# GLA head output moved to a token-major layout, with row-wise RMS statistics on ScalarE and transposes back to value-major

A Trainium2 kernel in raw Bass, reviewed for correctness before it was run.

## The reference

~~~python
import jax, jax.numpy as jnp
from jax import lax
import numpy as np
D_MODEL = 1024
BATCH = 1
SEQ = 128
DEPTH = 1
DEC_BATCH = 1
DEC_SEQ = 256
PAST_LEN = 128
GRID_W = 64
D_CONV = 512
CONV_W = 3
N_GLA_HEADS = 4
HEAD_DK = 128
HEAD_DV = 128
D_GLA_K = N_GLA_HEADS * HEAD_DK
D_GLA_V = N_GLA_HEADS * HEAD_DV
GLA_RANK = 16
GLA_GATE_NORM = 16.0
GLA_CHUNK = 64
N_EXPERTS = 64
TOP_K = 8
D_EXPERT = 256
D_SHARED = 256
ROUTED_SCALE = 2.5
EPS = 1e-6
SPLIT_SIZES = (D_CONV, D_CONV, D_CONV, D_GLA_K, D_GLA_K, D_GLA_V, D_GLA_V, GLA_RANK, GLA_RANK, D_MODEL, D_MODEL)
D_IN_PROJ = sum(SPLIT_SIZES)
kernel_name = "hybrid_diffusion_conv_gla_moe_step"
def rmsnorm(x, w):
    x32 = x.astype(jnp.float32)
    y = x32 * lax.rsqrt(jnp.mean(x32 * x32, axis=-1, keepdims=True) + EPS)
    return y.astype(x.dtype) * w
def conv3_rows(u, conv_w, conv_b, rows, row_len):
    bsz, l, ch = u.shape
    r = u.reshape(bsz, rows, row_len, ch)
    p = jnp.pad(r, ((0, 0), (0, 0), (1, 1), (0, 0)))
    y = (conv_w[0] * p[:, :, 0:row_len] + conv_w[1] * p[:, :, 1:row_len + 1]
         + conv_w[2] * p[:, :, 2:row_len + 2] + conv_b)
    return y.reshape(bsz, l, ch)
def gla_chunked(q, k, v, log_a, s0):
    bsz, nh, l, dk = q.shape
    dv = v.shape[-1]
    c = GLA_CHUNK
    n = l // c
    f32 = jnp.float32
    q = q.astype(f32).reshape(bsz, nh, n, c, dk)
    k = k.astype(f32).reshape(bsz, nh, n, c, dk)
    v = v.astype(f32).reshape(bsz, nh, n, c, dv)
    bcum = jnp.cumsum(log_a.astype(f32).reshape(bsz, nh, n, c, dk), axis=3)
    mask = jnp.tril(jnp.ones((c, c), dtype=bool))
    diff = bcum[:, :, :, :, None, :] - bcum[:, :, :, None, :, :]
    decay = jnp.exp(jnp.where(mask[:, :, None], diff, -jnp.inf))
    scores = jnp.sum(q[:, :, :, :, None, :] * k[:, :, :, None, :, :] * decay, axis=-1)
    o_intra = jnp.einsum('bhnij,bhnje->bhnie', scores, v)
    b_last = bcum[:, :, :, -1, :]
    k_tail = k * jnp.exp(b_last[:, :, :, None, :] - bcum)
    u = jnp.einsum('bhncd,bhnce->bhnde', k_tail, v)
    a_chunk = jnp.exp(b_last)
    def step(s, inp):
        a, uu = inp
        return a[..., None] * s + uu, s
    s_final, s_starts = lax.scan(step, s0.astype(f32),
                                 (jnp.moveaxis(a_chunk, 2, 0), jnp.moveaxis(u, 2, 0)))
    s_starts = jnp.moveaxis(s_starts, 0, 2)
    o_inter = jnp.einsum('bhncd,bhnde->bhnce', q * jnp.exp(bcum), s_starts)
    o = (o_intra + o_inter).reshape(bsz, nh, l, dv)
    return o, s_final
def to_heads(t, hd):
    bsz, l, _ = t.shape
    return t.reshape(bsz, l, N_GLA_HEADS, hd).transpose(0, 2, 1, 3)
def gla_mixer(q, k, v, g_out, lr_f, lr_b, w_decay, b_decay, gla_norm_w, s0_f, s0_b):
    bsz, l, _ = q.shape
    qh = to_heads(q, HEAD_DK) * (HEAD_DK ** -0.5)
    kh = to_heads(k, HEAD_DK)
    vh = to_heads(v, HEAD_DV)
    la_f = to_heads(jax.nn.log_sigmoid((lr_f @ w_decay[0] + b_decay[0]).astype(jnp.float32)) / GLA_GATE_NORM, HEAD_DK)
    la_b = to_heads(jax.nn.log_sigmoid((lr_b @ w_decay[1] + b_decay[1]).astype(jnp.float32)) / GLA_GATE_NORM, HEAD_DK)
    o_f, s_f = gla_chunked(qh, kh, vh, la_f, s0_f)
    flip = lambda t: jnp.flip(t, axis=2)
    o_b, s_b = gla_chunked(flip(qh), flip(kh), flip(vh), flip(la_b), s0_b)
    o = o_f + flip(o_b)
    o = o * lax.rsqrt(jnp.mean(o * o, axis=-1, keepdims=True) + EPS)
    o = o.astype(q.dtype) * gla_norm_w[None, :, None, :]
    o = o.transpose(0, 2, 1, 3).reshape(bsz, l, D_GLA_V)
    return o * jax.nn.silu(g_out), s_f.astype(q.dtype), s_b.astype(q.dtype)
def moe(h, w_router, b_router, w_gate_e, w_up_e, w_down_e, w_gate_s, w_up_s, w_down_s):
    bsz, l, d = h.shape
    t = h.reshape(bsz * l, d)
    scores = jax.nn.sigmoid((t @ w_router).astype(jnp.float32))
    _, idx = lax.top_k(scores + b_router.astype(jnp.float32), TOP_K)
    sel = jnp.take_along_axis(scores, idx, axis=-1)
    wts = sel / jnp.sum(sel, axis=-1, keepdims=True) * ROUTED_SCALE
    combine = jnp.sum(jax.nn.one_hot(idx, N_EXPERTS, dtype=jnp.float32) * wts[..., None], axis=1)
    hg = jnp.einsum('td,edf->tef', t, w_gate_e)
    hu = jnp.einsum('td,edf->tef', t, w_up_e)
    act = jax.nn.silu(hg) * hu * combine[..., None].astype(t.dtype)
    routed = jnp.einsum('tef,efd->td', act, w_down_e)
    shared = (jax.nn.silu(t @ w_gate_s) * (t @ w_up_s)) @ w_down_s
    return (routed + shared).reshape(bsz, l, d)
def trunk_layer(x, cond, rows, row_len, s0_f, s0_b, p):
    (w_mod, b_mod, norm1_w, w_in, conv_w, conv_b, w_decay, b_decay, gla_norm_w,
     w_br_conv, w_br_gla, w_out, norm2_w, w_router, b_router,
     w_gate_e, w_up_e, w_down_e, w_gate_s, w_up_s, w_down_s) = p
    mod = (jax.nn.silu(cond) @ w_mod + b_mod)[:, None, :]
    sh1, sc1, g1, sh2, sc2, g2 = jnp.split(mod, 6, axis=-1)
    h = rmsnorm(x, norm1_w) * (1 + sc1) + sh1
    points = np.cumsum(SPLIT_SIZES)[:-1].tolist()
    (u_in, gate_b, gate_c, q, k, v, g_out, lr_f, lr_b,
     gate_br_conv, gate_br_gla) = jnp.split(h @ w_in, points, axis=-1)
    y_conv = gate_b * conv3_rows(gate_c * u_in, conv_w, conv_b, rows, row_len)
    y_gla, s_f, s_b = gla_mixer(q, k, v, g_out, lr_f, lr_b, w_decay, b_decay, gla_norm_w, s0_f, s0_b)
    merged = (jax.nn.sigmoid(gate_br_conv) * (y_conv @ w_br_conv)
              + jax.nn.sigmoid(gate_br_gla) * (y_gla @ w_br_gla))
    x = x + g1 * (merged @ w_out)
    h2 = rmsnorm(x, norm2_w) * (1 + sc2) + sh2
    x = x + g2 * moe(h2, w_router, b_router, w_gate_e, w_up_e, w_down_e, w_gate_s, w_up_s, w_down_s)
    return x, s_f, s_b
def setup_inputs(seed: int = 0) -> dict:
    key = jax.random.key(seed)
    ks = jax.random.split(key, 32)
    nrm = lambda i, shape, s: jax.random.normal(ks[i], shape, jnp.float32) * s
    L = DEPTH
    return {
        "x_prompt": nrm(0, (BATCH, SEQ, D_MODEL), 1.0),
        "x_sample": nrm(1, (DEC_BATCH, DEC_SEQ, D_MODEL), 1.0),
        "state_gla": nrm(2, (DEC_BATCH, DEPTH, 2, N_GLA_HEADS, HEAD_DK, HEAD_DV), 0.5),
        "c": nrm(3, (DEC_BATCH, D_MODEL), 1.0),
        "c_ctx": nrm(4, (D_MODEL,), 1.0),
        "w_mod": nrm(5, (L, D_MODEL, 6 * D_MODEL), 0.5 * D_MODEL ** -0.5),
        "b_mod": nrm(6, (L, 6 * D_MODEL), 0.02),
        "norm1_w": 1.0 + nrm(7, (L, D_MODEL), 0.02),
        "w_in": nrm(8, (L, D_MODEL, D_IN_PROJ), D_MODEL ** -0.5),
        "conv_w": nrm(9, (L, CONV_W, D_CONV), CONV_W ** -0.5),
        "conv_b": nrm(10, (L, D_CONV), 0.02),
        "w_decay": nrm(11, (L, 2, GLA_RANK, D_GLA_K), GLA_RANK ** -0.5),
        "b_decay": nrm(12, (L, 2, D_GLA_K), 0.1),
        "gla_norm_w": 1.0 + nrm(13, (L, N_GLA_HEADS, HEAD_DV), 0.02),
        "w_br_conv": nrm(14, (L, D_CONV, D_MODEL), D_CONV ** -0.5),
        "w_br_gla": nrm(15, (L, D_GLA_V, D_MODEL), D_GLA_V ** -0.5),
        "w_out": nrm(16, (L, D_MODEL, D_MODEL), D_MODEL ** -0.5),
        "norm2_w": 1.0 + nrm(17, (L, D_MODEL), 0.02),
        "w_router": nrm(18, (L, D_MODEL, N_EXPERTS), D_MODEL ** -0.5),
        "b_router": nrm(19, (L, N_EXPERTS), 0.01),
        "w_gate_e": nrm(20, (L, N_EXPERTS, D_MODEL, D_EXPERT), D_MODEL ** -0.5),
        "w_up_e": nrm(21, (L, N_EXPERTS, D_MODEL, D_EXPERT), D_MODEL ** -0.5),
        "w_down_e": nrm(22, (L, N_EXPERTS, D_EXPERT, D_MODEL), D_EXPERT ** -0.5),
        "w_gate_s": nrm(23, (L, D_MODEL, D_SHARED), D_MODEL ** -0.5),
        "w_up_s": nrm(24, (L, D_MODEL, D_SHARED), D_MODEL ** -0.5),
        "w_down_s": nrm(25, (L, D_SHARED, D_MODEL), D_SHARED ** -0.5),
        "final_norm_w": 1.0 + nrm(26, (D_MODEL,), 0.02),
    }
def reference(x_prompt, x_sample, state_gla, c, c_ctx, w_mod, b_mod, norm1_w, w_in, conv_w, conv_b,
              w_decay, b_decay, gla_norm_w, w_br_conv, w_br_gla, w_out, norm2_w, w_router, b_router,
              w_gate_e, w_up_e, w_down_e, w_gate_s, w_up_s, w_down_s, final_norm_w):
    y_p = x_prompt
    y_s = x_sample
    ctx_len = x_prompt.shape[1]
    rows = x_sample.shape[1] // GRID_W
    s_zero = jnp.zeros((x_prompt.shape[0], N_GLA_HEADS, HEAD_DK, HEAD_DV), x_prompt.dtype)
    ctx_cond = c_ctx[None, :]
    new_states = []
    for l in range(DEPTH):
        p = (w_mod[l], b_mod[l], norm1_w[l], w_in[l], conv_w[l], conv_b[l], w_decay[l], b_decay[l],
             gla_norm_w[l], w_br_conv[l], w_br_gla[l], w_out[l], norm2_w[l], w_router[l], b_router[l],
             w_gate_e[l], w_up_e[l], w_down_e[l], w_gate_s[l], w_up_s[l], w_down_s[l])
        y_p, s_f, s_b = trunk_layer(y_p, ctx_cond, 1, ctx_len, s_zero, s_zero, p)
        new_states.append(jnp.stack([s_f, s_b], axis=1))
        y_s, _, _ = trunk_layer(y_s, c, rows, GRID_W, state_gla[:, l, 0], state_gla[:, l, 1], p)
    new_state_gla = jnp.stack(new_states, axis=1)
    y_prompt = rmsnorm(y_p, final_norm_w)
    y_sample = rmsnorm(y_s, final_norm_w)
    return (y_prompt, y_sample, new_state_gla)
_drawn_inputs = setup_inputs
def setup_inputs(seed=0):
    import zlib
    import numpy as np
    out = dict(_drawn_inputs(seed))
    spreads = {}
    factors = {'state_gla': 7.984,
     'conv_b': 21.588,
     'gla_norm_w': 17.115,
     'final_norm_w': 21.423,
     'norm2_w': 4.194}
    for name, (base, spread) in spreads.items():
        noise = np.random.default_rng([zlib.crc32(name.encode()), seed]).standard_normal(out[name].shape)
        drawn = base * np.exp(spread * noise) if base else spread * noise
        out[name] = __import__('jax').numpy.asarray(drawn.astype(out[name].dtype))
    for name, factor in factors.items():
        out[name] = (out[name] * factor).astype(out[name].dtype)
    return out
~~~

## The kernel before

This version passed the check below.

Parts that the change does not touch are left out, as marked.

~~~python
from contextlib import ExitStack
import concourse.bass as bass
from concourse import mybir
F32 = mybir.dt.float32
BF16 = mybir.dt.bfloat16
I32 = mybir.dt.int32
U8 = mybir.dt.uint8
ALU = mybir.AluOpType
ACT = mybir.ActivationFunctionType
AX = mybir.AxisListType
P = 128
D = 1024
KT = D // P
CTX = 128
LAT = 256
TOK = CTX + LAT
NT = TOK // P
SEQ_OF = [0, 1, 1]
ROWS = 128
GRID = 64
DC = 512
CT = DC // P
NH = 4
CHUNK = 64
NCH = TOK // CHUNK
RANK = 16
GATE_NORM = 16.0
NE = 64
TOPK = 8
DE = 256
ROUTED_SCALE = 2.5
EPS = 1e-6
CLAMP = 80.0 * GATE_NORM
C_U, C_GB, C_GC, C_Q, C_K, C_V, C_GO, C_LR = (512 * i for i in range(8))
C_GBC = C_LR + 2 * RANK
C_GBG = C_GBC + D
UNITS = 5
UNIT = 2048
NXS = 6
FAR = 8192.0
FIXED = 2
PRIOR = 65536.0
BIG, MIDDLE = FIXED + 8, FIXED + 22
# ... lines 44 to 56 left out
QUADS = plan_quads()
NQ = len(QUADS)
ON_CHIP = [15, 19, 23, 27, 31, 34]
NARROW = NE - FIXED - (MIDDLE - BIG)
ADDED = NQ - 2
ON_PE = [[], [4, 5], [8, 9]]
assert all(len(quad) == 2 for quad in QUADS[NQ - 3:])
SCAN = {0: [0, 1, 2, 3, 4, 5], 1: [1, 0, 5, 4, 3, 2]}
LAST = {0: CHUNK - 1, 1: 0}
MID = {0: CHUNK // 2 - 1, 1: CHUNK // 2}
def mods_after(unit):
    places = [("k", 0), ("k", 1), ("q", 0), ("q", 1), ("v", 1), ("go", 0), ("go", 1), ("gbc", 0),
              ("gbc", 3), ("gbc", 3), ("gbg", 0), ("gbg", 0), ("gbg", 1), ("gbg", 1), ("gbg", 2), ("gbg", 2)]
    return [("mod", 1 + n // KT, n % KT) for n, place in enumerate(places) if place == unit]
def plan_units():
    units = [("mod", 0, k) for k in range(KT)]
    for name in ("u", "gc", "gb", "k", "q", "v", "go"):
        for i in range(2):
            units += [(name, i)]
            units += mods_after((name, i))
    for name in ("gbc", "gbg"):
        for i in range(4):
            units += [(name, i)]
# ... lines 80 to 83 left out
def plan_jobs():
    jobs = [("mod", 0), ("cols",)] + [("xT", k) for k in range(4)] + [("modT",)]
    jobs += [("xT", k) for k in range(6, KT)]
    jobs += [("lrp",), ("u", 0), ("lr",), ("u", 1)] + [("z", 0, h) for h in range(NH)]
    jobs += [("u", 2)] + [("z", 1, h) for h in range(NH)] + [("u", 3)]
    for name in ("gc", "gb", "k", "q"):
        jobs += [(name, c) for c in range(CT)]
    jobs += [("v", t) for t in range(NT)]
    jobs += [("go", c) for c in range(CT)]
    jobs += [("kt", d, h) for d in range(2) for h in range(NH)]
    jobs += [("mod", 1)]
    jobs += [("sc", d, 0) for d in range(2)]
    for h in range(NH):
        jobs += [("up", d, h, i) for d in range(2) for i in range(2)]
        jobs += [("gbc", h), ("o", h)]
        if h + 1 < NH:
            jobs += [("sc", d, h + 1) for d in range(2)]
        if h:
            jobs += [("ss", h - 1)]
    jobs += [("ss", NH - 1)]
    jobs += [("gbc", n) for n in range(NH, KT)]
    jobs += [("gbg", n) for n in range(6)] + [("mod", 2)] + [("gbg", n) for n in range(6, KT)]
    for n in range(KT):
        jobs += [("mc", n), ("mg", n)]
    for t in range(NT):
        jobs += [("out", i, t) for i in range(2)]
        if t:
            jobs += [("hT", t - 1, i) for i in range(2)] + [("r", t - 1)]
    jobs += [("sgu", 0)] + [("hT", NT - 1, i) for i in range(2)] + [("r", NT - 1)]
    jobs += [("cnt",), ("pos",)]
    jobs += [("order",), ("sgu", 1), ("sgu", 2), ("ranks",)]
    jobs += [("shT", t) for t in range(NT)]
    jobs += [("sy", t, i) for t in range(NT) for i in range(2)]
    return jobs
def program(nc, x_prompt, x_sample, state_gla, c, c_ctx, w_mod, b_mod, norm1_w, w_in, conv_w, conv_b,
            w_decay, b_decay, gla_norm_w, w_br_conv, w_br_gla, w_out, norm2_w, w_router, b_router,
            w_gate_e, w_up_e, w_down_e, w_gate_s, w_up_s, w_down_s, final_norm_w,
            y_prompt, y_sample, new_state):
    units = plan_units()
    unit_at = {u: n for n, u in enumerate(units)}
    jobs = plan_jobs()
    bank_of = {("xT", 4): 6, ("xT", 5): 7}
    turn_of = {("xT", 4): 0, ("xT", 5): 0}
    taken = [0] * 6 + [1] * 2
    apart = [("mod", 1), ("mod", 2)]
    in_turn = [j for j in jobs if j not in apart]
    early, late = in_turn.index(("go", CT - 1)) + 1, in_turn.index(("sgu", 0))
    late_bank = [7, 0, 1] + [2 + n % 5 for n in range(len(in_turn) - late - 3 - 2 * NT)] + [3, 4, 5, 6, 3, 4]
    for n, j in enumerate(in_turn):
        bank_of[j] = n % 6 if n < early else (n - early) % 8 if n < late else late_bank[n - late]
    for j, after in zip(apart, (("kt", 1, 1), ("gbg", 1))):
        bank_of[j] = bank_of[after]
    for j in jobs:
        turn_of[j] = taken[bank_of[j]]
        taken[bank_of[j]] += 1
    h2_dram = nc.dram_tensor("h2_rows", [TOK, D], F32).ap()
    mods_dram = nc.dram_tensor("mod_rows_out", [4, 2, D], F32).ap()
    rows_dram = nc.dram_tensor("expert_rows", [TOK * TOPK, D], F32).ap()
    with ExitStack() as ctx:
        def sem(name):
            return ctx.enter_context(nc.semaphore(name))
        SIZE = 53200
        arena = ctx.enter_context(nc.sbuf_tensor("arena", [P, SIZE], F32))
        banks = [ctx.enter_context(nc.psum_tensor(f"bank{i}", [P, 512], F32)) for i in range(8)]
# ... lines 148 to 171 left out
        gb_sb = at(a_mix + 1536 + CT * conv_rows, CT, TOK)
        kT = at(a_mix, NH, TOK)
        qT = at(a_mix + 1536, NH, TOK)
        v_sb = at(a_mix + 3072, NT, DC)
        merged = at(a_mix, KT, TOK)
        a_conv = take(1536)
        y_conv = at(a_conv, CT, TOK)
        junk = at(a_conv, D)
        a_gla = take(1536)
        y_gla = at(a_gla, NH, TOK)
        tmp = at(a_gla, 2, 512)
        a_rms = take(1536)
        rms_o = at(a_rms, NH, TOK)
        x1n = at(a_rms, D)
        a_sq = take(768)
        squares = at(a_sq, 2, TOK)
        scale2_rows = at(a_sq, 2, D)
        shift2_rows = at(a_sq + 2 * D, 2, D)
        conv_acc = at(take(conv_rows), conv_rows)
        a_s0 = take(1024)
        state0 = at(a_s0, 2 * NH, P)
        new_st = at(take(1024), 2 * NH, P)
        a_st = take(4 * TOK)
        masked = at(a_st, 2, TOK)
        take(4 * 3 * UNIT - top[0])
        expert_w = at(0, NXS, 3 * UNIT)
        a_decay = take(3072)
        zz = at(a_decay, 2, NH, TOK)
# ... lines 200 to 215 left out
        cond_cols = at(a_cum, KT, 32)
        cum = at(a_cum, 2, NH, TOK)
        x1 = at(a_cum, NT, D)
        a_h2 = take(3072)
# ... lines 220 to 255 left out
        restart = at(take(TOK), TOK)
        mask = [arena[:, a:a + TOK // 4].bitcast(U8) for a in (take(TOK // 4), take(TOK // 4))]
        strips = at(take(P), P)
        take(P)
        rows_in = at(take(P), P)
        chosen_row = at(take(4), 2, 2)
        take(28)
        modT = at(take(96), 4, 4, 2)
        cols = at(take(44), 44)
        scale1 = at(take(16), KT, 2)
        scond = at(take(16), 2, KT)
        total = at(take(24), 24)
        a_last = at(take(48), 2, 24)
        router_b = at(take(NE), NE)
        x_T = at(a_z, KT, P)
        act_e = at(a_z + 1024, DE)
        actT_e = at(a_z + 1280, DE)
        qv = at(a_z + 1536, 2, 2, NT, 4)
        order_i = at(a_z + 1584, NE).bitcast(I32)
        wt = at(a_z + 1648, 4)
        rows_i = at(a_z + 1652, 4, 2).bitcast(I32)
        count_row = at(a_z + 1664, NE)
        room = at(a_z + 1728, NE)
        token_of = at(a_z + 1792, 2)
        assert a_z + 1794 <= top[0]
# ... lines 281 to 291 left out
        before = arena[:, a_before:top[0]].bitcast(BF16)
        ones_b = arena[:, take(64):top[0]].bitcast(BF16)
        chosen_b = arena[:, take(96):top[0]].bitcast(BF16).rearrange("p (t e) -> p t e", t=NT)
        deal = {128: at(a_before, 128), 96: at(a_before + 128, 96), 64: at(a_iota, 64), 32: at(a_iota + 64, 32)}
        ident = at(take(P), P)
        ones = at(take(P), P)
        stat = at(take(16), 16)
        stat2 = at(take(16), 16)
        sem_names = ("mods_stored mods_spread sum_chain no_rows_ready rows_zeroed token_no_ready places_ready first_tile_summed spilled tile_folded cond_in cond_zeroed strips_ready shared_in chosen_ready perm_ready order_ready vals_ready tokens_ready moe_done norm_w_in rows_in routed_ready final_sq final_sqrt final_ready mean_ready low_summed ssil_ready state_done out_done zeroed scale_ready norm2_in small_in x_in state_in wd_in lr_in mod_b_in router_in x_again_in "
                     "act_chain dve_chain pool_chain mod_unit_used mod_unit_added mods_added "
                     "consts cond_ready sumsq xn_ready mod_ready rstd_ready "
                     "abs_ready log_ready cum_ready last_ready exp_ready fac_ready conv_done "
                     "sq_ready ro_ready sqrt_ready gla_ready merged_ready x1_ready "
                     "x1_sq x1_sqrt h2_ready h2_out").split()
        S = {n: sem(n) for n in sem_names}
        unit_in = [sem(f"unit_in{i}") for i in range(UNITS)]
        bank_full = [sem(f"bank_full{i}") for i in range(8)]
        bank_free = [sem(f"bank_free{i}") for i in range(8)]
        def bank(job):
            return banks[bank_of[job]]
        def full(eng, job):
            eng.wait_ge(bank_full[bank_of[job]], turn_of[job] + 1)
        def last_in(b):
            return [j for j in jobs if bank_of[j] == b][-1]
        def drained(eng, job):
            eng.wait_ge(bank_free[bank_of[job]], turn_of[job] + 1)
        def free(ins, job):
            ins.then_inc(bank_free[bank_of[job]], 1)
        w_in0, w_mod0 = w_in[0], w_mod[0]
        w_in_col = {"u": C_U, "gb": C_GB, "gc": C_GC, "q": C_Q, "k": C_K, "v": C_V, "go": C_GO,
                    "gbc": C_GBC, "gbg": C_GBG}
        def last_job(u):
            if u[0] == "mod":
# ... lines 325 to 350 left out
        def unit_arrived(eng, u):
            n = unit_at[u]
            eng.wait_ge(unit_in[n % UNITS], 16 * (n // UNITS + 1))
        def add_modulation(eng, g, k, link):
            u = ("mod", g, k)
            unit_arrived(eng, u)
# ... lines 357 to 374 left out
        X = []
# ... lines 376 to 556 left out
        def pool_experts(pool, link):
            x = X[0]
            bound["gather"] = pool.to_reg(TOK - 1)
            bound["scatter"] = pool.to_reg(TOK * TOPK - 1)
            pool.wait_ge(S["gla_ready"], 1)
            full(pool, ("mod", 2))
            link(pool.memset(no_rows, 0.0))
# ... lines 564 to 883 left out
        def vector_part_a(dve, link):
# ... lines 885 to 981 left out
            for d in range(2):
                b = chunks(cum, d)
                last = b[:, :, LAST[d]:LAST[d] + 1].to_broadcast([P, 24, CHUNK])
                mid = b[:, :, MID[d]:MID[d] + 1].to_broadcast([P, 24, CHUNK])
                dve.tensor_copy(a_last[:, d, :], b[:, :, LAST[d]])
                dve.tensor_tensor(chunks(tail_f, d), last, b, ALU.subtract)
# ... lines 988 to 1009 left out
            for d in range(2):
                for n, f in enumerate((tail_f, key_f, qry_f, cum)):
                    if d == 0 and n % 2 == 0:
                        for k in (n, n + 1):
                            add_modulation(dve, 1, k, link)
                    dve.wait_ge(S["exp_ready"], 4 * d + n + 1)
                    src, job = (kT, ("k", NH - 1)) if n < 2 else (qT, ("q", NH - 1))
                    drained(dve, job)
                    dve.tensor_tensor(f[:, d], f[:, d], src, ALU.mult).then_inc(S["fac_ready"], 1)
            for k in range(4, KT):
                add_modulation(dve, 1, k, link)
            mod_bias(1)
            dve.wait_ge(S["state_in"], 16)
            def norms(h):
                job = ("ss", h)
                full(dve, job)
                ins = dve.tensor_scalar(rms_o[:, h, :], bank(job)[:, 0:TOK], 1.0 / P, EPS, ALU.mult, ALU.add)
                free(ins, job)
                drained(dve, job)
            for h in range(NH):
                for d in range(2):
                    job = ("sc", d, h)
                    full(dve, job)
                    if h >= 2:
                        full(dve, ("o", h - 2))
                    ins = dve.copy_predicated(masked[:, h % 2, :], mask[d], bank(job)[:, 0:TOK])
                    if d == 0:
                        free(ins, job)
                        drained(dve, job)
                link(ins)
                both = masked[:, h % 2, :].rearrange("p (t i) -> p t i", t=NT)
                free(dve.scalar_tensor_tensor(out=both, in0=ident.unsqueeze(1).to_broadcast([P, NT, P]), scalar=1.0,
                                              in1=both, op0=ALU.add, op1=ALU.mult), ("sc", 1, h))
                for d in range(2):
                    scan, w = SCAN[d], 4 * d + h
                    up = [bank(("up", d, h, ch % 2))[:, P * (ch // 2):P * (ch // 2) + P] for ch in scan]
                    decay = [a_last[:, d, NCH * h + ch:NCH * h + ch + 1] for ch in scan]
                    for i in range(2):
                        full(dve, ("up", d, h, i))
                    link(dve.tensor_copy(states[:, w, 0, :], up[0]))
                    def step(out, old, n):
                        return dve.scalar_tensor_tensor(out=out, in0=old, scalar=decay[n], in1=up[n],
                                                        op0=ALU.mult, op1=ALU.add)
                    link(step(new_st[:, w, :], states[:, w, 0, :], 1))
                    link(step(states[:, w, 1, :], state0[:, w, :], 2))
                    for n in (3, 4):
                        job = ("up", d, h, scan[n] % 2)
                        free(step(states[:, w, n - 1, :], states[:, w, n - 2, :], n), job)
                        drained(dve, job)
                job = ("o", h)
                full(dve, job)
                dve.wait_ge(S["sq_ready"], h + 1)
                drained(dve, ("go", h))
                ins = dve.scalar_tensor_tensor(out=y_gla[:, h, :], in0=bank(job)[:, 0:TOK], scalar=cols[:, 32 + h:33 + h],
                                               in1=y_gla[:, h, :], op0=ALU.mult, op1=ALU.mult)
                free(ins, job)
                drained(dve, job)
                if h:
                    norms(h - 1)
            dve.sem_inc(S["state_done"], 1)
            norms(NH - 1)
            dve.sem_inc(S["ro_ready"], 1)
            dve.wait_ge(S["sqrt_ready"], 1)
            link(dve.reciprocal(rms_o, rms_o))
            link(dve.tensor_tensor(y_gla, y_gla, rms_o, ALU.mult))
            dve.sem_inc(S["gla_ready"], 1)
            for k in range(KT):
                add_modulation(dve, 2, k, link)
            mod_bias(2)
            dve.wait_ge(S["norm2_in"], 16 * 4)
            for q in range(2):
                r = slice(32 * q, 32 * q + 2)
                link(dve.scalar_tensor_tensor(out=mod_rows[r, 2, :], in0=mod_rows[r, 2, :], scalar=1.0,
                                              in1=norm2_rows[r, :], op0=ALU.add, op1=ALU.mult))
            dve.sem_inc(S["mod_ready"], 1)
            for n in range(KT):
                job = ("mc", n)
                full(dve, job)
                drained(dve, ("gbc", n))
                ins = dve.tensor_tensor(merged[:, n, :], bank(job)[:, 0:TOK], g_conv[:, n, :], ALU.mult)
                free(ins, job)
# ... lines 1091 to 1096 left out
                link(dve.tensor_tensor(merged[:, n, :], merged[:, n, :], g_gla[:, n, :], ALU.add))
            dve.sem_inc(S["merged_ready"], 1)
            dve.wait_ge(S["x_again_in"], 32)
            def residual(t):
                for i in range(2):
# ... lines 1102 to 1106 left out
                    if n >= 2:
                        dve.wait_ge(S["x1_ready"], n - 1)
                    ins = dve.tensor_tensor(tmp[:, n % 2, :], bank(job)[:, :], g1_rows[:, SEQ_OF[t], part], ALU.mult)
                    free(ins, job)
                    drained(dve, job)
                    dve.tensor_tensor(x1[:, t, part], x1[:, t, part], tmp[:, n % 2, :], ALU.add).then_inc(S["x1_ready"], 1)
            def second_norm(t):
                dve.wait_ge(S["x1_sq"], 3 * t + 1)
                link(dve.tensor_scalar(stat[:, 3 + t:4 + t], stat[:, t:t + 1], 1.0 / D, EPS, ALU.mult, ALU.add))
                for i in range(2):
                    part = slice(512 * i, 512 * i + 512)
                    dve.wait_ge(S["x1_ready"], 2 * t + i + 1)
                    ins = dve.tensor_tensor(x1n[:, part], x1[:, t, part], scale2_rows[:, SEQ_OF[t], part], ALU.mult)
                link(ins)
# ... lines 1121 to 1288 left out
        def _(sp):
            sp.dma_start(scond[:, 0, :], c_ctx.rearrange("(p k) -> p k", k=KT)).then_inc(S["cond_in"], 16)
            sp.dma_start(scond[:, 1, :], c.rearrange("b (p k) -> (b p) k", k=KT)).then_inc(S["cond_in"], 16)
            for n, u in enumerate(units):
# ... lines 1293 to 1300 left out
                sp.dma_start(unit_view(u), unit_source(u)).then_inc(unit_in[n % UNITS], 16)
            sp.wait_ge(S["merged_ready"], 1)
            for n, w in enumerate((w_gate_s, w_up_s)):
                sp.dma_start(shared_w[:, n, :], w[0].rearrange("(p k) f -> p (k f)", p=P)).then_inc(S["shared_in"], 16)
# ... lines 1305 to 1307 left out
            for t in range(NT):
                for i in range(2):
                    sp.dma_start(all_rows[t][:, 4 * i:4 * i + 4, :], no_rows.unsqueeze(1).to_broadcast([P, 4, D]))                        .then_inc(S["rows_zeroed"], 16)
            sp.wait_ge(S["out_done"], 16)
            def store_h2(t):
# ... lines 1313 to 1379 left out
        def _(act):
# ... lines 1381 to 1394 left out
            for q in range(4):
                act.dma_start(mod_rows[32 * q:32 * q + 2, :, :], bm[q:q + 1].to_broadcast([2, 3, 512])).then_inc(S["mod_b_in"], 16)
            loads = [(0, norm1_w[0], 8), (8, norm2_w[0], 8), (28, conv_b[0], 4)]
            for r, src, n in loads:
# ... lines 1399 to 1417 left out
            act.dma_start(state0, state_gla[0, 0].rearrange("w h k v -> k (w h) v")).then_inc(S["state_in"], 16)
            act.dma_start(router_b, b_router.to_broadcast([P, NE])).then_inc(S["router_in"], 16)
            act.dma_start(wr, w_router[0].rearrange("(p k) n -> p k n", p=P)).then_inc(S["router_in"], 16)
            act.wait_ge(S["scale_ready"], 1)
# ... lines 1422 to 1428 left out
            for n in range(CT):
                full(act, ("u", n))
                free(act.activation(u_sb[:, n, :], bank(("u", n))[:, 0:TOK], ACT.Copy), ("u", n))
            drained(act, ("z", 1, NH - 1))
            zf = zz.rearrange("p a b c -> p (a b c)")
            cf = cum.rearrange("p a b c -> p (a b c)")
            link(act.activation(cf, zf, ACT.Abs))
            link(act.activation(cf, cf, ACT.Exp, scale=-1.0))
            link(act.activation(cf, cf, ACT.Ln, bias=1.0))
            act.sem_inc(S["log_ready"], 1)
            for n in range(CT):
                full(act, ("gb", n))
                free(act.activation(gb_sb[:, n, :], bank(("gb", n))[:, 0:TOK], ACT.Copy), ("gb", n))
            for d in range(2):
                act.wait_ge(S["last_ready"], d + 1)
                act.activation(a_last[:, d, :], a_last[:, d, :], ACT.Exp, scale=1.0 / GATE_NORM)
                for f in (tail_f, key_f, qry_f, cum):
                    act.activation(f[:, d], f[:, d], ACT.Exp, scale=1.0 / GATE_NORM).then_inc(S["exp_ready"], 1)
            act.wait_ge(S["conv_done"], 1)
            for name, dst, scale in (("k", kT, 1.0), ("q", qT, float(P) ** -0.5)):
                for n in range(CT):
                    full(act, (name, n))
                    free(act.activation(dst[:, n, :], bank((name, n))[:, 0:TOK], ACT.Copy, scale=scale), (name, n))
            for t in range(NT):
                full(act, ("v", t))
                free(act.activation(v_sb[:, t, :], bank(("v", t))[:, :], ACT.Copy), ("v", t))
            for n in range(CT):
                full(act, ("go", n))
                free(act.activation(y_gla[:, n, :], bank(("go", n))[:, 0:TOK], ACT.Silu), ("go", n))
            for d in range(2):
                for h in range(NH):
                    full(act, ("kt", d, h))
                    free(act.activation(k_tail[:, d, h, :], bank(("kt", d, h))[:, 0:TOK], ACT.Copy), ("kt", d, h))
            def gate(name, dst, tiles=range(KT)):
                for n in tiles:
                    full(act, (name, n))
                    free(act.activation(dst[:, n, :], bank((name, n))[:, 0:TOK], ACT.Sigmoid), (name, n))
            for h in range(NH):
                gate("gbc", g_conv, [h])
                full(act, ("o", h))
                if h >= 2:
                    act.wait_ge(bank_full[bank_of[("ss", h - 2)]], turn_of[("ss", h - 2)] + 1)
                act.activation(squares[:, h % 2, :], bank(("o", h))[:, 0:TOK], ACT.Square).then_inc(S["sq_ready"], 1)
            act.wait_ge(S["ro_ready"], 1)
            act.activation(rms_o, rms_o, ACT.Sqrt).then_inc(S["sqrt_ready"], 1)
            act.dma_start(x1[:, 0, :], x_prompt[0]).then_inc(S["x_again_in"], 16)
            act.dma_start(x1[:, 1:3, :], x_sample[0].rearrange("(t p) d -> p t d", p=P)).then_inc(S["x_again_in"], 16)
            for q in range(2):
                for s in range(2):
                    r = 32 * q + s
                    act.dma_start(norm2_rows[r:r + 1, :], norm2_w[:, 512 * q:512 * q + 512]).then_inc(S["norm2_in"], 16)
            act.wait_ge(S["state_done"], 1)
            act.dma_start(new_state[0, 0].rearrange("w h k v -> k (w h) v"), new_st).then_inc(S["out_done"], 16)
            gate("gbc", g_conv, range(NH, KT))
            gate("gbg", g_gla, range(KT - 1))
            act.wait_ge(S["mod_ready"], 2)
            for kind in range(4):
# ... lines 1486 to 1489 left out
            def spread_mods():
                act.wait_ge(S["out_done"], 16)
                act.wait_ge(S["mods_stored"], 16 * 8)
                for kind, rows in enumerate((g1_rows, shift2_rows, scale2_rows, g2_rows)):
                    act.dma_start(rows.rearrange("p s d -> p (s d)"),
                                  mods_dram[kind:kind + 1].rearrange("a s d -> a (s d)").to_broadcast([P, 2 * D]))\
                        .then_inc(S["mods_spread"], 16)
            gate("gbg", g_gla, [KT - 1])
            spread_mods()
            def square(t, i):
                part = slice(512 * i, 512 * i + 512)
                act.wait_ge(S["x1_ready"], 2 * t + i + 1)
                link(act.activation(junk[:, part], x1[:, t, part], ACT.Square, accum_out=stat[:, 8 * i + t:8 * i + t + 1]))
                act.sem_inc(S["x1_sq"], 1)
            def root(t):
                act.wait_ge(S["x1_sqrt"], t + 1)
                link(act.activation(stat2[:, 8 + t:9 + t], stat[:, 11 + t:12 + t], ACT.Sqrt))
                act.sem_inc(S["x1_sq"], 1)
            def second_norm(t):
# ... lines 1509 to 1511 left out
            def features(t, i):
                job = ("hT", t, i)
                full(act, job)
                free(act.activation(hT[:, 4 * i:4 * i + 4, P * t:P * t + P], bank(job).rearrange("p (k s) -> p k s", s=P),
                                    ACT.Copy), job)
            def router_scores(t):
                job = ("r", t)
# ... lines 1519 to 1538 left out
            act_experts(act, X[0])
            act.dma_start(last_w, final_norm_w.unsqueeze(0).to_broadcast([P, D])).then_inc(S["norm_w_in"], 16)
            spill(act, act_spill)
            act.activation(stat2[:, 15:16], ones[:, 0:1], ACT.Sqrt)
            for t in range(NT):
                for i in range(2):
                    part = slice(512 * i, 512 * i + 512)
                    act.wait_ge(S["routed_ready"], 2 * t + i + 1)
                    act.activation(y_shared[:, t, part], x1[:, t, part], ACT.Square,
                                   accum_out=stat2[:, t + 3 * i:t + 3 * i + 1]).then_inc(S["final_sq"], 1)
                act.wait_ge(S["mean_ready"], t + 1)
                act.activation(stat[:, t + 6:t + 7], stat[:, t:t + 1], ACT.Sqrt).then_inc(S["final_sqrt"], 1)
        @block.tensor
        def _(pe):
# ... lines 1553 to 1555 left out
            def start(job):
                if turn_of[job]:
                    pe.wait_ge(bank_free[bank_of[job]], turn_of[job])
                return bank(job)
            def finish(ins, job):
                ins.then_inc(bank_full[bank_of[job]], 1)
            def modulation(u):
                job, k = ("mod", u[1]), u[2]
# ... lines 1564 to 1581 left out
            def project_part(name, n, first, last):
# ... lines 1583 to 1589 left out
                if last == KT:
                    finish(ins, job)
            def project(name, ncols, first=0):
                for n in range(first, ncols):
                    project_part(name, n, 0, KT)
# ... lines 1595 to 1628 left out
            for k in range(KT):
                drained(pe, ("xT", k))
                r = slice(32 * (k % 4), 32 * (k % 4) + 32)
                ins = pe.matmul(ps[r, 0:TOK], lrw[:, k, :], hT[:, k, :], start=(k < 4), stop=(k >= 4), skip_group_check=True)
            finish(ins, job)
            project("u", 1)
            drained(pe, ("lrp",))
            pe.wait_ge(S["strips_ready"], 1)
            job = ("lr",)
            finish(pe.matmul(start(job)[:, 0:TOK], strips, lr_part, start=True, stop=True), job)
            project("u", 2, 1)
            drained(pe, ("lr",))
            pe.wait_ge(S["wd_in"], 32 * NH)
            def decays(d):
                for h in range(NH):
                    job = ("z", d, h)
                    ps = start(job)
                    r = slice(32 * h, 32 * h + 32)
                    finish(pe.matmul(ps[:, 0:TOK], wd[r, d, P * h:P * h + P], lrT[r, :], start=True, stop=True), job)
            decays(0)
            project("u", 3, 2)
            decays(1)
            project("u", 4, 3)
            for name in ("gc", "gb", "k", "q"):
                project(name, CT)
            for t in range(NT):
                job = ("v", t)
                ps = start(job)
                for i in range(2):
                    arrived(("v", i))
                    w = unit_view(("v", i))
                    for k in range(KT):
                        ins = pe.matmul(ps[:, 256 * i:256 * i + 256], hT[:, k, P * t:P * t + P], w[:, k, :],
                                        start=(k == 0), stop=(k == KT - 1))
                finish(ins, job)
            project("go", CT)
            for d in range(2):
                for h in range(NH):
                    job = ("kt", d, h)
                    ps = start(job)
                    pe.wait_ge(S["fac_ready"], 4 * d + 1)
                    for t in range(NT):
                        ins = pe.transpose(ps[:, P * t:P * t + P], tail_f[:, d, h, P * t:P * t + P], ident)
                    finish(ins, job)
            sum_modulation(1)
            pe.wait_ge(S["fac_ready"], 8)
            pe.wait_ge(S["state_in"], 16)
            drained(pe, ("v", NT - 1))
            def sums(h):
                job = ("ss", h)
                ps = start(job)
                pe.wait_ge(S["sq_ready"], h + 1)
                finish(pe.matmul(ps[:, 0:TOK], ones, squares[:, h % 2, :], start=True, stop=True), job)
            def chunk_scores(h):
                for d in range(2):
                    job = ("sc", d, h)
                    ps = start(job)
                    for t in range(NT):
                        ins = pe.matmul(ps[:, P * t:P * t + P], key_f[:, d, h, P * t:P * t + P],
                                        qry_f[:, d, h, P * t:P * t + P], start=True, stop=True)
                    finish(ins, job)
            chunk_scores(0)
            for h in range(NH):
                for d in range(2):
                    drained(pe, ("kt", d, h))
                    ups = [start(("up", d, h, i)) for i in range(2)]
                    done = {}
                    for ch in sorted(SCAN[d][:5]):
                        r = CHUNK * (ch % 2)
                        done[ch % 2] = pe.matmul(ups[ch % 2][:, P * (ch // 2):P * (ch // 2) + P],
                                                 k_tail[r:r + CHUNK, d, h, P * (ch // 2):P * (ch // 2) + P],
                                                 v_sb[r:r + CHUNK, ch // 2, P * h:P * h + P], start=True, stop=True)
                    for i in range(2):
                        finish(done[i], ("up", d, h, i))
                project_part("gbc", h, 0, 4)
                job = ("o", h)
                ps = start(job)
                drained(pe, ("sc", 1, h))
                for t in range(NT):
                    pe.matmul(ps[:, P * t:P * t + P], v_sb[:, t, P * h:P * h + P], masked[:, h % 2, P * t:P * t + P],
                              start=(t == 0), stop=False, skip_group_check=True)
                project_part("gbc", h, 4, KT)
                for d in range(2):
                    if d and h + 1 < NH:
                        chunk_scores(h + 1)
                    for i in range(2):
                        drained(pe, ("up", d, h, i))
                    scan = SCAN[d]
                    w = 4 * d + h
                    starts = [(scan[1], states[:, w, 0, :]), (scan[2], state0[:, w, :]), (scan[3], states[:, w, 1, :]),
                              (scan[4], states[:, w, 2, :]), (scan[5], states[:, w, 3, :])]
                    for n, (ch, st) in enumerate(starts):
                        ins = pe.matmul(bank(("o", h))[:, CHUNK * ch:CHUNK * ch + CHUNK], st,
                                        cum[:, d, h, CHUNK * ch:CHUNK * ch + CHUNK],
                                        start=False, stop=(d == 1 and n == 4), skip_group_check=True)
                finish(ins, ("o", h))
                if h:
                    sums(h - 1)
            sums(NH - 1)
            project("gbc", KT, NH)
            project("gbg", 6)
            sum_modulation(2)
            project("gbg", KT, 6)
            pe.wait_ge(S["gla_ready"], 1)
            for n in range(KT):
                for name, y in (("c", y_conv), ("g", y_gla)):
                    job, u = ("m" + name, n), ("wb" + name, n // 4)
                    ps = start(job)
                    arrived(u)
                    w = unit_view(u)
                    for k in range(CT):
                        ins = pe.matmul(ps[:, 0:TOK], w[:, k, P * (n % 4):P * (n % 4) + P], y[:, k, :],
                                        start=(k == 0), stop=(k == CT - 1))
                    finish(ins, job)
            pe.wait_ge(S["merged_ready"], 1)
            def project_out(t):
                for i in range(2):
                    job = ("out", i, t)
                    ps = start(job)
                    for j in range(2):
# ... lines 1749 to 1751 left out
                        for k in range(KT):
                            ins = pe.matmul(ps[:, 256 * j:256 * j + 256], merged[:, k, P * t:P * t + P], w[:, k, :],
                                            start=(k == 0), stop=(k == KT - 1))
                    finish(ins, job)
            def to_features(t):
                for i in range(2):
# ... lines 1758 to 1760 left out
                    for k in range(4):
                        ins = pe.transpose(ps[:, P * k:P * k + P], h2[:, t, 512 * i + P * k:512 * i + P * k + P], ident)
                    finish(ins, job)
            def route(t):
                for i in range(2):
# ... lines 1766 to 1858 left out
_INS = ["x_prompt", "x_sample", "state_gla", "c", "c_ctx", "w_mod", "b_mod", "norm1_w", "w_in", "conv_w", "conv_b",
        "w_decay", "b_decay", "gla_norm_w", "w_br_conv", "w_br_gla", "w_out", "norm2_w", "w_router", "b_router",
        "w_gate_e", "w_up_e", "w_down_e", "w_gate_s", "w_up_s", "w_down_s", "final_norm_w"]
_OUTS = [((1, CTX, D), "float32"), ((1, LAT, D), "float32"), ((1, 1, 2, NH, P, P), "float32")]
def kernel(**inputs):
# ... lines 1864 to 1869 left out
    for name in _INS:
        a = _np.ascontiguousarray(inputs[name])
        arrays[f"in_{name}_dram"] = a
        args.append(nc.dram_tensor(f"in_{name}_dram", a.shape, _mybir.dt.from_np(a.dtype), kind="ExternalInput").ap())
    for i, (shape, dtype) in enumerate(_OUTS):
        dt = _mybir.dt.from_np(_np.dtype(dtype))
        args.append(nc.dram_tensor(f"out_{i}_dram", shape, dt, kind="ExternalOutput").ap())
# ... lines 1877 to 1880 left out
~~~

## The change

The per-head GLA output is now accumulated with tokens on partitions, so the mean square over a head's values becomes a free-axis accumulation on ScalarE instead of a matmul against ones. ScalarE copies each head into `o_rows` and sums its squares into `head_sq`. After the last head, one small sqrt and reciprocal and one broadcast multiply normalise all twelve (tile, head) blocks. TensorE then transposes the rows back, and VectorE applies the norm weight and the SiLU gate. This frees the head loop of VectorE from waiting on the same head's output bank and shrinks the sqrt and reciprocal from 4 x 384 columns to 12.

~~~diff
--- before.py
+++ after.py
@@ -97,12 +97,10 @@
         jobs += [("up", d, h, i) for d in range(2) for i in range(2)]
         jobs += [("gbc", h), ("o", h)]
         if h + 1 < NH:
             jobs += [("sc", d, h + 1) for d in range(2)]
-        if h:
-            jobs += [("ss", h - 1)]
-    jobs += [("ss", NH - 1)]
-    jobs += [("gbc", n) for n in range(NH, KT)]
+    jobs += [("gbc", n) for n in range(NH, NH + 2)] + [("oT", h) for h in range(NH)]
+    jobs += [("gbc", n) for n in range(NH + 2, KT)]
     jobs += [("gbg", n) for n in range(6)] + [("mod", 2)] + [("gbg", n) for n in range(6, KT)]
     for n in range(KT):
         jobs += [("mc", n), ("mg", n)]
     for t in range(NT):
@@ -180,12 +178,12 @@
         a_gla = take(1536)
         y_gla = at(a_gla, NH, TOK)
         tmp = at(a_gla, 2, 512)
         a_rms = take(1536)
-        rms_o = at(a_rms, NH, TOK)
+        o_rows = at(a_rms, NT, NH, P)
         x1n = at(a_rms, D)
         a_sq = take(768)
-        squares = at(a_sq, 2, TOK)
+        squares = at(a_sq, P)
         scale2_rows = at(a_sq, 2, D)
         shift2_rows = at(a_sq + 2 * D, 2, D)
         conv_acc = at(take(conv_rows), conv_rows)
         a_s0 = take(1024)
@@ -264,8 +262,9 @@
         cols = at(take(44), 44)
         scale1 = at(take(16), KT, 2)
         scond = at(take(16), 2, KT)
         total = at(take(24), 24)
+        head_sq, head_rms = total[:, 0:NT * NH], total[:, NT * NH:2 * NT * NH]
         a_last = at(take(48), 2, 24)
         router_b = at(take(NE), NE)
         x_T = at(a_z, KT, P)
         act_e = at(a_z + 1024, DE)
@@ -300,9 +299,9 @@
         sem_names = ("mods_stored mods_spread sum_chain no_rows_ready rows_zeroed token_no_ready places_ready first_tile_summed spilled tile_folded cond_in cond_zeroed strips_ready shared_in chosen_ready perm_ready order_ready vals_ready tokens_ready moe_done norm_w_in rows_in routed_ready final_sq final_sqrt final_ready mean_ready low_summed ssil_ready state_done out_done zeroed scale_ready norm2_in small_in x_in state_in wd_in lr_in mod_b_in router_in x_again_in "
                      "act_chain dve_chain pool_chain mod_unit_used mod_unit_added mods_added "
                      "consts cond_ready sumsq xn_ready mod_ready rstd_ready "
                      "abs_ready log_ready cum_ready last_ready exp_ready fac_ready conv_done "
-                     "sq_ready ro_ready sqrt_ready gla_ready merged_ready x1_ready "
+                     "ro_ready sqrt_ready rows_normed gla_ready merged_ready x1_ready "
                      "x1_sq x1_sqrt h2_ready h2_out").split()
         S = {n: sem(n) for n in sem_names}
         unit_in = [sem(f"unit_in{i}") for i in range(UNITS)]
         bank_full = [sem(f"bank_full{i}") for i in range(8)]
@@ -1019,14 +1018,8 @@
             for k in range(4, KT):
                 add_modulation(dve, 1, k, link)
             mod_bias(1)
             dve.wait_ge(S["state_in"], 16)
-            def norms(h):
-                job = ("ss", h)
-                full(dve, job)
-                ins = dve.tensor_scalar(rms_o[:, h, :], bank(job)[:, 0:TOK], 1.0 / P, EPS, ALU.mult, ALU.add)
-                free(ins, job)
-                drained(dve, job)
             for h in range(NH):
                 for d in range(2):
                     job = ("sc", d, h)
                     full(dve, job)
@@ -1055,26 +1048,29 @@
                     for n in (3, 4):
                         job = ("up", d, h, scan[n] % 2)
                         free(step(states[:, w, n - 1, :], states[:, w, n - 2, :], n), job)
                         drained(dve, job)
-                job = ("o", h)
+            dve.sem_inc(S["state_done"], 1)
+            for h in range(NH):
+                drained(dve, ("o", h))
+            link(dve.tensor_scalar(head_rms, head_sq, 1.0 / P, EPS, ALU.mult, ALU.add))
+            dve.sem_inc(S["ro_ready"], 1)
+            dve.wait_ge(S["sqrt_ready"], 1)
+            link(dve.reciprocal(head_rms, head_rms))
+            each = o_rows.rearrange("p t h d -> p (t h) d")
+            link(dve.tensor_tensor(each, each, head_rms.unsqueeze(2).to_broadcast([P, NT * NH, P]), ALU.mult))
+            dve.sem_inc(S["rows_normed"], 1)
+            add_modulation(dve, 2, 0, link)
+            for h in range(NH):
+                job = ("oT", h)
                 full(dve, job)
-                dve.wait_ge(S["sq_ready"], h + 1)
                 drained(dve, ("go", h))
                 ins = dve.scalar_tensor_tensor(out=y_gla[:, h, :], in0=bank(job)[:, 0:TOK], scalar=cols[:, 32 + h:33 + h],
                                                in1=y_gla[:, h, :], op0=ALU.mult, op1=ALU.mult)
                 free(ins, job)
                 drained(dve, job)
-                if h:
-                    norms(h - 1)
-            dve.sem_inc(S["state_done"], 1)
-            norms(NH - 1)
-            dve.sem_inc(S["ro_ready"], 1)
-            dve.wait_ge(S["sqrt_ready"], 1)
-            link(dve.reciprocal(rms_o, rms_o))
-            link(dve.tensor_tensor(y_gla, y_gla, rms_o, ALU.mult))
             dve.sem_inc(S["gla_ready"], 1)
-            for k in range(KT):
+            for k in range(1, KT):
                 add_modulation(dve, 2, k, link)
             mod_bias(2)
             dve.wait_ge(S["norm2_in"], 16 * 4)
             for q in range(2):
@@ -1464,14 +1460,17 @@
                     full(act, (name, n))
                     free(act.activation(dst[:, n, :], bank((name, n))[:, 0:TOK], ACT.Sigmoid), (name, n))
             for h in range(NH):
                 gate("gbc", g_conv, [h])
-                full(act, ("o", h))
-                if h >= 2:
-                    act.wait_ge(bank_full[bank_of[("ss", h - 2)]], turn_of[("ss", h - 2)] + 1)
-                act.activation(squares[:, h % 2, :], bank(("o", h))[:, 0:TOK], ACT.Square).then_inc(S["sq_ready"], 1)
+                job = ("o", h)
+                full(act, job)
+                act.activation(o_rows[:, :, h, :], bank(job)[:, 0:TOK].rearrange("p (t d) -> p t d", t=NT), ACT.Copy)
+                for t in range(NT):
+                    ins = act.activation(squares, bank(job)[:, P * t:P * t + P], ACT.Square,
+                                         accum_out=head_sq[:, NH * t + h:NH * t + h + 1])
+                free(ins, job)
             act.wait_ge(S["ro_ready"], 1)
-            act.activation(rms_o, rms_o, ACT.Sqrt).then_inc(S["sqrt_ready"], 1)
+            act.activation(head_rms, head_rms, ACT.Sqrt).then_inc(S["sqrt_ready"], 1)
             act.dma_start(x1[:, 0, :], x_prompt[0]).then_inc(S["x_again_in"], 16)
             act.dma_start(x1[:, 1:3, :], x_sample[0].rearrange("(t p) d -> p t d", p=P)).then_inc(S["x_again_in"], 16)
             for q in range(2):
                 for s in range(2):
@@ -1673,13 +1672,14 @@
             sum_modulation(1)
             pe.wait_ge(S["fac_ready"], 8)
             pe.wait_ge(S["state_in"], 16)
             drained(pe, ("v", NT - 1))
-            def sums(h):
-                job = ("ss", h)
+            def rows_to_values(h):
+                job = ("oT", h)
                 ps = start(job)
-                pe.wait_ge(S["sq_ready"], h + 1)
-                finish(pe.matmul(ps[:, 0:TOK], ones, squares[:, h % 2, :], start=True, stop=True), job)
+                for t in range(NT):
+                    ins = pe.transpose(ps[:, P * t:P * t + P], o_rows[:, t, h, :], ident)
+                finish(ins, job)
             def chunk_scores(h):
                 for d in range(2):
                     job = ("sc", d, h)
                     ps = start(job)
@@ -1704,9 +1704,9 @@
                 job = ("o", h)
                 ps = start(job)
                 drained(pe, ("sc", 1, h))
                 for t in range(NT):
-                    pe.matmul(ps[:, P * t:P * t + P], v_sb[:, t, P * h:P * h + P], masked[:, h % 2, P * t:P * t + P],
+                    pe.matmul(ps[:, P * t:P * t + P], masked[:, h % 2, P * t:P * t + P], v_sb[:, t, P * h:P * h + P],
                               start=(t == 0), stop=False, skip_group_check=True)
                 project_part("gbc", h, 4, KT)
                 for d in range(2):
                     if d and h + 1 < NH:
@@ -1716,17 +1716,18 @@
                     scan = SCAN[d]
                     w = 4 * d + h
                     starts = [(scan[1], states[:, w, 0, :]), (scan[2], state0[:, w, :]), (scan[3], states[:, w, 1, :]),
                               (scan[4], states[:, w, 2, :]), (scan[5], states[:, w, 3, :])]
-                    for n, (ch, st) in enumerate(starts):
-                        ins = pe.matmul(bank(("o", h))[:, CHUNK * ch:CHUNK * ch + CHUNK], st,
-                                        cum[:, d, h, CHUNK * ch:CHUNK * ch + CHUNK],
+                    for n, (ch, st) in enumerate(sorted(starts, key=lambda a: a[0])):
+                        r, c = CHUNK * (ch % 2), P * (ch // 2)
+                        ins = pe.matmul(bank(("o", h))[r:r + CHUNK, c:c + P], cum[:, d, h, CHUNK * ch:CHUNK * ch + CHUNK], st,
                                         start=False, stop=(d == 1 and n == 4), skip_group_check=True)
                 finish(ins, ("o", h))
-                if h:
-                    sums(h - 1)
-            sums(NH - 1)
-            project("gbc", KT, NH)
+            project("gbc", NH + 2, NH)
+            pe.wait_ge(S["rows_normed"], 1)
+            for h in range(NH):
+                rows_to_values(h)
+            project("gbc", KT, NH + 2)
             project("gbg", 6)
             sum_modulation(2)
             project("gbg", KT, 6)
             pe.wait_ge(S["gla_ready"], 1)
~~~

## The check

The check is the build for the chip, then a run in the instruction-level simulator with its race detector on. The run must end, and the outputs must be finite and agree with the reference within bounds. The ways it can end:

A. it passes
B. a data race: two accesses to the same memory (SBUF, PSUM or DRAM) that nothing orders, a PSUM bank conflict among them
C. a semaphore race: a wait that different increments can meet, or an increment or clear that is not ordered with a wait and can change what the wait sees
D. deadlock or hang: instructions wait on each other for ever, whether the build finds the cycle, the simulator stops, or the run times out
E. NaN or inf turns up in an output or on the way
F. wrong values: finite, but they differ from the reference by more than the check allows
G. a read of memory that was never written or still holds another tile's data, or an access out of bounds
H. the build refuses the kernel: no space, an operand or instruction that the hardware rules do not allow, or a check of the builder such as low-precision accumulation
I. the chip stops the program with an error

## The review, before the run

**Layout.** `masked` is [j, i], so as stationary operand with `v_sb[:, t, ...]` moving it gives [i, dv]. The inter-chunk product `cum[dk, 64].T @ st[dk, dv]` lands at `r, c = CHUNK * (ch % 2), P * (ch // 2)`, which is token 64·ch in the same layout. Output starts at partition 0 or 64, both legal. `sorted` only reorders sums and keeps each state with its chunk.

**PSUM bits.** `start=(t == 0)` clears the bank on all four quadrants. Tiles 1 and 2 then overwrite and set their bits, so every later 64-partition matmul adds. The interleaved gate projection uses another bank.

**Banks.** Four "ss" jobs are replaced by four "oT" jobs, so the count between `early` and `late` is unchanged and later banks do not move. Counting from `early`:
- sc use banks 0 and 1, up use 2–5, gbc h uses 6 and o h uses 7, in every trip.
- gbc 4 and 5 use 0 and 1, oT 0–3 use 2–5, and gbc 6 and 7 use 6 and 7.
- gbg 0–5 use 0–5, and `("mod", 2)` shares bank 1 after gbg 1.

TensorE's program order matches this list per bank.

**Bank 7.** Its output jobs are now freed by ScalarE on the last Square. TensorE's `start` for o(h+1) waits for that. VectorE no longer reads the bank, so the bank has one reader.

**Deadlock.**
- VectorE's head loop needs only sc, up and `full(dve, ("o", h - 2))`, which still guards `masked[h % 2]`.
- ScalarE's `ro_ready` needs VectorE's `drained(dve, ("o", h))`, which needs only ScalarE's earlier work.
- TensorE waits for `rows_normed` after gbc 4 and 5, whose banks were freed by sc of head 3.
- The early `add_modulation(dve, 2, 0, link)` needs unit mod(2,0). Five units before it is gbc unit 0, finished at head 1, so it can arrive.
- The order of k stays 0..7, so the unit counts hold.

**`o_rows`.** ScalarE copies, then three Squares; the last carries `free`, and engine order covers the copy. VectorE waits for all four heads, scales in place under `link`, then raises `rows_normed`. `x1n` reuses the space only after VectorE has seen every oT bank full.

**`head_sq`, `head_rms`.** The slices hold 12 + 12 of the 24 columns in `total`. The index `NH * t + h` matches `(t h)` in `each`. VectorE's visible earlier work leads through `fac_ready` and TensorE to ScalarE's first write, so the old use of `total` should be finished. A semaphore on an activation with `accum_out` is already used for `final_sq`.

**Reuse after `ro_ready`.** The `x1` load covers `cum`. `scale2_rows` covers `squares` and most of `state0`. All readers finished before the o banks were drained, which precedes `ro_ready`. `state_done` moved earlier, but each `new_st` write is linked.

**Transposes and gate.** Three 128x128 fp32 transposes per bank follow the pattern of "kt". VectorE multiplies by `cols[:, 32 + h:33 + h]` per dv partition and by `y_gla`, so the algebra equals the old form. EPS and 1/P are unchanged.

**Least trusted place.** `act.activation(squares, ...)` writes the same 128 columns three times per head with no `link` between. Nothing reads them, and one in-order engine issues all of the writes. It is a fault only if the detector counts write after write on one engine, and elsewhere this code links such writes.

The second doubt is the early modulation add. Its accumulator's address is not shown, and it would hurt only if it overlapped `o_rows`. The group-1 adds already run beside most live GLA buffers, but not beside `o_rows`.

Chances: A 70, B 14, C 2, D 4, E 1, F 4, G 2, H 3, I 0.

Forecast: A

## The result

The version failed with a data race.

~~~text
RaceCondition: Single-core race (core 0)
WRITE(arena) without proper synchronization with prior op WRITE(arena) which is Activation instruction #85, but this WRITE is only synchronized with Activation instructions through #82.
Prior Instruction I-3422 : ACT Activation out=[dt.float32@arena_set+19496:[[53200, 128], [1, 128]], dt.float32@arena_set+52364:[[53200, 128], [1, 1]]] in=[dt.float32@bank7_set:[[512, 128], [1, 128]], 0, 1, 0] func=ActivationFunctionType.Square 
Current Instruction I-3423 : ACT Activation out=[dt.float32@arena_set+19496:[[53200, 128], [1, 128]], dt.float32@arena_set+52368:[[53200, 128], [1, 1]]] in=[dt.float32@bank7_set+128:[[512, 128], [1, 128]], 0, 1, 0] func=ActivationFunctionType.Square 
~~~

## The repair

A later version passed the same check. Against the failing version:

~~~diff
--- before.py
+++ after.py
@@ -176,27 +176,27 @@
         y_conv = at(a_conv, CT, TOK)
         junk = at(a_conv, D)
         a_gla = take(1536)
         y_gla = at(a_gla, NH, TOK)
         tmp = at(a_gla, 2, 512)
         a_rms = take(1536)
         o_rows = at(a_rms, NT, NH, P)
         x1n = at(a_rms, D)
         a_sq = take(768)
-        squares = at(a_sq, P)
         scale2_rows = at(a_sq, 2, D)
         shift2_rows = at(a_sq + 2 * D, 2, D)
         conv_acc = at(take(conv_rows), conv_rows)
         a_s0 = take(1024)
         state0 = at(a_s0, 2 * NH, P)
         new_st = at(take(1024), 2 * NH, P)
         a_st = take(4 * TOK)
         masked = at(a_st, 2, TOK)
+        squares = [at(a, 2, NT, P) for a in (a_sq, a_st + 2 * TOK)]
         take(4 * 3 * UNIT - top[0])
         expert_w = at(0, NXS, 3 * UNIT)
         a_decay = take(3072)
         zz = at(a_decay, 2, NH, TOK)
         k_tail = at(a_decay, 2, NH, TOK)
         g1_rows = at(a_decay, 2, D)
         a_fac = take(6144)
         tail_f = at(a_fac, 2, NH, TOK)
         key_f = at(a_fac + 3072, 2, NH, TOK)
@@ -1459,19 +1459,19 @@
                 for n in tiles:
                     full(act, (name, n))
                     free(act.activation(dst[:, n, :], bank((name, n))[:, 0:TOK], ACT.Sigmoid), (name, n))
             for h in range(NH):
                 gate("gbc", g_conv, [h])
                 job = ("o", h)
                 full(act, job)
                 act.activation(o_rows[:, :, h, :], bank(job)[:, 0:TOK].rearrange("p (t d) -> p t d", t=NT), ACT.Copy)
                 for t in range(NT):
-                    ins = act.activation(squares, bank(job)[:, P * t:P * t + P], ACT.Square,
+                    ins = act.activation(squares[h // 2][:, h % 2, t, :], bank(job)[:, P * t:P * t + P], ACT.Square,
                                          accum_out=head_sq[:, NH * t + h:NH * t + h + 1])
                 free(ins, job)
             act.wait_ge(S["ro_ready"], 1)
             act.activation(head_rms, head_rms, ACT.Sqrt).then_inc(S["sqrt_ready"], 1)
             act.dma_start(x1[:, 0, :], x_prompt[0]).then_inc(S["x_again_in"], 16)
             act.dma_start(x1[:, 1:3, :], x_sample[0].rearrange("(t p) d -> p t d", p=P)).then_inc(S["x_again_in"], 16)
             for q in range(2):
                 for s in range(2):
                     r = 32 * q + s
~~~

## Which parts matter

Each of these was run through the same check:

- only the part of the repair at lines 1468 to 1468 (from `ins = act.activation(squares, bank(job)[:, P * t:P * t + P], ACT.Squar`) of the failing version: was refused by the build ("IndexError: too many indices for AP: access pattern is 1-dimensional, but 4 were indexed /   line 1878, in kernel: program(nc, *args) /   line 1375, in program: @block.scalar")
- the repair without its part at lines 185 to 185 (from `squares = at(a_sq, P)`) of the failing version: passed the check

## Why

**The fault.** The new head loop on ScalarE runs three Squares per head, and each writes its elementwise result to the same scratch:

`ins = act.activation(squares, bank(job)[:, P * t:P * t + P], ACT.Square, accum_out=...)`, with `squares = at(a_sq, P)`.

Nothing stands between one trip of `for t in range(NT)` and the next. Only the Square left in `ins` after the loop gets an increment, through `free(ins, job)`. ScalarE therefore rewrites 128 columns while no wait shows that the previous write has finished.

**How the message fits.** Both instructions write `arena_set+19496` with `[1, 128]`, so the overlap is complete. One reads `bank7_set`, the other `bank7_set+128`, so they are t = 0 and t = 1 of one head. Their accumulator columns are 52364 and 52368, four apart. That is `NH * t + h` for adjacent t, so `head_sq` is not what collides.

The count also fits. ScalarE's last wait before the Squares is `full(act, job)` on the "o" job. TensorE could start that job only after the previous user of bank 7 was freed. For head 0 that user is kt(1, 3), and for later heads it is the last Square of the head before.

After that freeing instruction ScalarE issues one gate activation, one Copy into `o_rows`, then Square t = 0. That is three steps, as from #82 to #85, if the numbers count consecutive activations. The wait therefore covers nothing later than #82, and #85 is unordered with the next write. Between heads the last Square's `free`, TensorE's `start` and ScalarE's `full` do order the writes.

The old code reused `squares[:, h % 2, :]` only after waiting on `bank_full` of ("ss", h - 2). That wait stood behind both the earlier write and its reader. It left together with the sums job.

**The repair.** `squares` becomes two regions of 2 x NT x P = 768 columns each. One is at `a_sq`, whose `take(768)` it fills. The other is at `a_st + 2 * TOK`, the half of `take(4 * TOK)` beyond `masked`. The call indexes `squares[h // 2][:, h % 2, t, :]`, so the twelve Squares have twelve separate blocks. No two write the same bytes, and no order among them is needed. This removes the overlap itself rather than hiding it from the check.

The new definition and the new index work as a pair. The index line alone was refused by the build with an IndexError, because `squares` was still one plain tile. Deleting the old `squares = at(a_sq, P)` has nothing to do with the cure. The repair without that deletion passed, because the later binding replaces the name.

**Not settled.** The message does not say which head it was. A `link` around the first two Squares of each head should also order the writes, at the price of waits (not run). The definition of `link` is among the lines left out.

## On a chip

No harm is to be expected on a chip, so this is the checker's objection: in the code shown nothing reads `squares`, and the sums that matter go to distinct `accum_out` columns. This rests on the code and on the page "PSUM — Partial Sum Buffer" of the Trainium skill, which says ScalarE's queue is strict FIFO; no chip run is shown.

## The review in hindsight

The review found the exact place, named it least trusted, and still forecast A with 14 on B. The step that weighed it too lightly is: "Nothing reads them, and one in-order engine issues all of the writes. It is a fault only if the detector counts write after write on one engine". The first sentence bears on harm to the values, not on whether the check accepts the writes. The condition in the second was left open, although the passing kernel gives evidence on it.

In VectorE's head loop two `copy_predicated` instructions write the same `masked[:, h % 2, :]`, under different masks. Between them stand `free(ins, job)` and `drained(dve, job)`, so the engine waits on its own increment before writing that tile again. On ScalarE, `square` writes `junk[:, part]` again for each t and wraps it in `link`. The final Squares into `y_shared[:, t, part]` have separate destinations and no link.

The old wait on ("ss", h - 2) before reusing `squares` was also dropped by the change. The review noted that "elsewhere this code links such writes" and should have weighed that as evidence for B.

Its checks of banks, layout, semaphore counts and column indices agree with the later passing run.

## What to carry to other kernels

A throwaway output is still a write: when an accumulating instruction is put in a loop, check that its elementwise destination differs per trip or that a wait stands between trips. Here the check did not take issue order on ScalarE as ordering two writes to the same bytes. When a change removes a consumer job, look for buffers whose reuse was ordered only by the wait on that job. Separate scratch blocks cost space but need no semaphore between those writes; check that earlier and later users of that space are still ordered with them.
